# A change to a kernel

A Trainium2 kernel in raw Bass. Each change is traced through the code before it is run; then its result is given, and at the end why.

## The inputs

From the reference program:

~~~python
D_MODEL = 1024
BATCH = 1
SEQ = 256
DEPTH = 4
CHUNK = 64
N_MIXERS = 3
N_LAYERS_A = (DEPTH + 2) // 3
N_LAYERS_B = (DEPTH + 1) // 3
N_LAYERS_C = DEPTH // 3
RMS_EPS = 1e-6
N_MOD = 6
D_FF = -(-8 * D_MODEL // (3 * 256)) * 256
M_D_INNER = 2 * D_MODEL
M_HEAD_DIM = 64
M_HEADS = M_D_INNER // M_HEAD_DIM
M_GROUPS = 8
M_D_STATE = 128
M_D_CONV = 4
M_CONV_DIM = M_D_INNER + 2 * M_GROUPS * M_D_STATE
M_D_IN_PROJ = M_D_INNER + M_CONV_DIM + M_HEADS
R_HEAD_DIM = 64
R_HEADS = D_MODEL // R_HEAD_DIM
R_DECAY_LORA = max(32, int(round(1.8 * D_MODEL ** 0.5 / 32)) * 32)
R_AAA_LORA = max(32, int(round(1.8 * D_MODEL ** 0.5 / 32)) * 32)
R_GATE_LORA = max(32, int(round(0.6 * D_MODEL ** 0.8 / 32)) * 32)
R_GN_EPS = 64e-5
F_HEAD_DIM = 64
F_HEADS = D_MODEL // F_HEAD_DIM
Q_BLOCK = 128
kernel_name = 'hybrid_ssd_rwkv7_fox_adaln_trunk'
~~~

The reference program's inputs, by name, type and shape:

~~~text
x: float32 [1, 256, 1024]
c: float32 [1, 1024]
ada_w: float32 [4, 1024, 6144]
ada_b: float32 [4, 6144]
norm1_w: float32 [4, 1024]
norm2_w: float32 [4, 1024]
ffn_w1: float32 [4, 1024, 2816]
ffn_w3: float32 [4, 1024, 2816]
ffn_w2: float32 [4, 2816, 1024]
m_in_w: float32 [2, 1024, 6176]
m_conv_w: float32 [2, 4, 4096]
m_conv_b: float32 [2, 4096]
m_dt_bias: float32 [2, 32]
m_A_log: float32 [2, 32]
m_D: float32 [2, 32]
m_norm_w: float32 [2, 2048]
m_out_w: float32 [2, 2048, 1024]
r_mix: float32 [1, 6, 1024]
r_w_rkv: float32 [1, 3, 1024, 1024]
r_w0: float32 [1, 1024]
r_w1: float32 [1, 1024, 64]
r_w2: float32 [1, 64, 1024]
r_a0: float32 [1, 1024]
r_a1: float32 [1, 1024, 64]
r_a2: float32 [1, 64, 1024]
r_g1: float32 [1, 1024, 160]
r_g2: float32 [1, 160, 1024]
r_k_k: float32 [1, 1024]
r_k_a: float32 [1, 1024]
r_r_k: float32 [1, 16, 64]
r_lnx_w: float32 [1, 1024]
r_lnx_b: float32 [1, 1024]
r_out_w: float32 [1, 1024, 1024]
f_qkvf_w: float32 [1, 1024, 3088]
f_fgate_b: float32 [1, 16]
f_q_norm_w: float32 [1, 64]
f_k_norm_w: float32 [1, 64]
f_out_w: float32 [1, 1024, 1024]
~~~

## The kernel

This version passes the check below. Parts that the changes do not touch are left out, as marked.

~~~python
from contextlib import ExitStack
import math
import numpy as np
import concourse.bass as bass
from concourse import mybir
ALU = mybir.AluOpType
ACT = mybir.ActivationFunctionType
AX = mybir.AxisListType
F32 = mybir.dt.float32
F32R = mybir.dt.float32r
P = 128
D = 1024
S = 256
DEPTH = 4
KD = D // P
TT = S // P
NB = 512
DFF = 2816
KF = DFF // P
M_IN = 2048
M_KT = M_IN // P
# ... lines 22 to 36 left out
UNITS = 5
# ... lines 38 to 47 left out
NVEC = _at
NVT = -(-NVEC // P)
N_ROWS = 9
VEC_LAYOUT = {"c": "a d -> (a d)", "norm1_w": "a d -> (a d)", "norm2_w": "a d -> (a d)", "m_conv_w": "a b d -> (a b d)",
              "m_conv_b": "a d -> (a d)", "m_norm_w": "a d -> (a d)", "r_mix": "a b d -> (a b d)", "r_r_k": "a b d -> (a b d)"}
for _n in ("r_w0", "r_a0", "r_k_k", "r_k_a", "r_lnx_w", "r_lnx_b"):
    VEC_LAYOUT[_n] = "a d -> (a d)"
def vector_parts():
    out = []
    for name, n in VECTORS:
        r = 0
        while r < n:
            at = COL[name] + r
            m = min(n - r, P - at % P)
            out.append((name, r, m, at % P, at // P))
            r += m
    return out
def trunk(nc, t, out):
    with ExitStack() as ctx:
        def sb(name, shape):
            return ctx.enter_context(nc.sbuf_tensor(name, shape, F32))
        def sem(name):
            return ctx.enter_context(nc.semaphore(name))
        base = -(-nc.sbuf_base // 32) * 32
        ARENA = 25600
        arena = sb("arena", [P, ARENA])
        hT = sb("hT", [P, KD, S])
        assert nc.sbuf_base == base + 4 * (ARENA + KD * S)
        def part(name, off, *shape):
            return nc.alloc_sbuf_tensor_at(name, [P, *shape], F32R, offset=base + 4 * off)
        x = sb("x", [P, TT, D])
        ring = sb("ring", [P, RING, SLOT])
        gate = sb("gate", [P, 2, D])
        vcol = sb("vcol", [P, NVEC])
        mcol = sb("mcol", [P, 32])
        nsc = sb("nsc", [P, 2, KD])
        ident = sb("ident", [P, P])
# ... lines 85 to 87 left out
        after = sb("after", [P, P])
# ... lines 89 to 93 left out
        small = sb("small", [P, 8])
        epsc = sb("epsc", [P, 3])
        dskip = sb("dskip", [P, 2, M_KT])
        qkw = sb("qkw", [P, 2])
        rowb = sb("rowb", [P, 160])
        pend = sb("pend", [P, KD, NC])
        w_hi = ctx.enter_context(nc.sbuf_tensor("w_hi", [P, UNITS, UNIT], F32R))
        w_lo = ctx.enter_context(nc.sbuf_tensor("w_lo", [P, UNITS, UNIT], F32R))
# ... lines 102 to 105 left out
        g_hi = part("g_hi", 2048, KF, S)
        g_lo = part("g_lo", 7680, KF, S)
# ... lines 108 to 111 left out
        psum_acc = [ctx.enter_context(nc.psum_tensor(f"psum_acc{i}", [P, NB], F32)) for i in range(4)]
        psum_act = [ctx.enter_context(nc.psum_tensor(f"psum_act{i}", [P, NB], F32)) for i in range(2)]
        psum_dve = [ctx.enter_context(nc.psum_tensor(f"psum_dve{i}", [P, NB], F32)) for i in range(2)]
# ... lines 115 to 125 left out
        vrow = carve(8192, NVT, P)
        xn = carve(0, TT, D)
        gx = carve(13312, 3, NB)
# ... lines 129 to 136 left out
        zs = carve(15360, 2, NB)
# ... lines 138 to 140 left out
        fv = carve(4096, TT, D)
        fsq = carve(8192, 2, NB)
        frs = carve(9216, 2, NB)
# ... lines 144 to 163 left out
        r_hgS = sb("r_hgS", [P, 2, S])
        act_full, act_free = sem("act_bank_full"), sem("act_bank_free")
        dve_full, dve_free = sem("dve_bank_full"), sem("dve_bank_free")
        acc_full, acc_free = sem("acc_full"), sem("acc_free")
        act_step, dve_step, pool_step = sem("act_step"), sem("dve_step"), sem("pool_step")
        landed = [sem(f"slot_landed{i}") for i in range(RING)]
# ... lines 170 to 175 stand in the diff
        consts, vec_landed, x_landed, row_landed = sem("consts"), sem("vectors_landed"), sem("x_landed"), sem("rows_landed")
        cond_ready, mod_ready = sem("cond_ready"), sem("mod_ready")
        x_ready, rstd_ready, xn_ready = sem("x_ready"), sem("rstd_ready"), sem("xn_ready")
        wdt_landed = sem("narrow_weight_landed")
        dt_raw, dt_e, dt_done = sem("dt_raw"), sem("dt_e"), sem("dt_done")
        xbc_silu, seg_ready, decay_ready, gmat_ready = sem("xbc_silu"), sem("seg_ready"), sem("decay_ready"), sem("gmat_ready")
        z_ready, yz_ready, sq_ready, rs_ready, yn_ready = (sem("z_ready"), sem("yz_ready"), sem("sq_ready"),
                                                          sem("rs_ready"), sem("yn_ready"))
        yn_done = sem("yn_done")
        f_sq, f_rs, f_qk = sem("fox_sq"), sem("fox_rs"), sem("fox_qk_ready")
        f_max, f_exp, f_norm = sem("fox_max"), sem("fox_exp"), sem("fox_norm")
        xs_ready = sem("rwkv_xs_ready")
        r_v2a, r_a2v = sem("rwkv_dve_to_act"), sem("rwkv_act_to_dve")
        r_v2p, r_a2p, ns_ready = sem("rwkv_dve_to_pe"), sem("rwkv_act_to_pe"), sem("rwkv_ns_ready")
        out_landed = sem("out_landed")
# ... lines 191 to 204 left out
        def load_ada(l, i):
            m, k = divmod(i, 4)
            add(("ada", l, i), (slice(0, SLOT), t["ada_w"][l][256 * k:256 * k + 256, m * D:(m + 1) * D].rearrange(
                "(k p) n -> p k n", p=P), P, D))
        def load_cols(how, key, w, n0):
            how(key, (slice(0, SLOT), rows(w, n0, 256), P, 256))
        def load_down(how, key, w, i):
            how((*key, i), (slice(0, SLOT), w[256 * i:256 * i + 256, :].rearrange("(k p) n -> p k n", p=P), P, D))
        def load_ffn(l):
            pending = list(range(NADA)) if l + 1 < DEPTH else []
            for i in range(KF // 2):
                for m, w in enumerate(("ffn_w1", "ffn_w3")):
# ... lines 217 to 225 left out
        for l in range(DEPTH):
# ... lines 227 to 238 left out
            elif l % 3 == 1:
                add(("lora",), (slice(0, 512), rows(t["r_w1"][0], 0, LORA), P, LORA),
                    (slice(512, 1024), rows(t["r_a1"][0], 0, LORA), P, LORA),
                    (slice(1024, 2048), t["r_w2"][0], (0, 64), 0),
                    (slice(1024, 2048), t["r_a2"][0], (64, 128), 0))
                add(("g1",), (slice(0, 1280), rows(t["r_g1"][0], 0, LORA_G), P, LORA_G))
# ... lines 245 to 247 left out
                add(("g2",), (slice(0, 1024), t["r_g2"][0, 0:128], (0, 128), 0),
                    (slice(1024, 2048), t["r_g2"][0, 128:160], (0, 32), 0))
# ... lines 250 to 265 left out
        for n, parts in enumerate(loads):
            total[n % RING] += 16 * len(parts)
            arrive_at.append(total[n % RING])
        n_vec_dmas = len(vector_parts())
# ... lines 270 to 277 left out
        def _(pe):
# ... lines 279 to 308 left out
            def next_unit():
                u = count["unit"]
                count["unit"] += 1
                pe.wait_ge(split_ready, u + 1)
# ... lines 313 to 319 left out
            def down(key, nk, lhs, ready=None, splits=True):
                d = count["down"]
                count["down"] += 1
                if d:
                    pe.wait_ge(acc_free, 4 * d)
# ... lines 325 to 379 left out
            def columns(pieces):
# ... lines 381 to 385 left out
            def modulation_a(l):
                pe.wait_ge(ada_used, NADA * l + 8)
                columns((0, 1))
            def modulation_b(l):
                pe.wait_ge(ada_used, NADA * (l + 1))
                for m in (2, 5):
                    for nh in range(2):
                        b = open_bank("dve")
                        close_bank("dve", mm(b[:, :], ones[:, :], ada[:, m * D + nh * NB:m * D + (nh + 1) * NB]))
                columns((3, 4))
            norms = [0]
            def norm(l, which):
                note(("norm", l, which))
                for j in range(4):
                    who = ("act", "dve")[j % 2]
                    b = open_bank(who)
                    for u in range(2):
                        for tt in range(TT):
                            if j == 0 and u == 0:
                                pe.wait_ge(xn_ready, 2 * norms[0] + tt + 1)
# ... lines 406 to 411 left out
                else:
                    count["split norms"] = count.get("split norms", 0) + 1
                    pe.wait_ge(h_split, 4 * count["split norms"])
            def ffn(l):
# ... lines 416 to 419 left out
                down(("down2", l), KF, lambda k, tt: (g_hi[:, k, tt * P:(tt + 1) * P], g_lo[:, k, tt * P:(tt + 1) * P]),
                     lambda k: pe.wait_ge(g_split, KF // 2 * l + k // 2 + 1))
# ... lines 422 to 527 left out
            def rwkv():
# ... lines 529 to 596 left out
                for B in range(4):
                    def gram(q, lh, rh):
                        pr = slice(64 * q, 64 * q + 64)
                        b = open_bank("dve")
                        for i in range(2):
                            for tt in range(TT):
                                ts = slice(tt * P, (tt + 1) * P)
# ... lines 604 to 657 left out
                for c in range(NC):
                    tt, par = c // 2, c % 2
                    pr = slice(64 * par, 64 * par + 64)
                    cs = slice(c * CH, (c + 1) * CH)
                    if c:
                        read_out("dve", jobs["dve"])
                    for q in range(2):
                        qr = slice(64 * q, 64 * q + 64)
# ... lines 666 to 670 left out
                    for q in range(2):
                        qr = slice(64 * q, 64 * q + 64)
# ... lines 673 to 698 left out
                for j in range(4):
                    b = open_bank("dve")
                    close_bank("dve", mm(b[:, :], halves[:, :], arena[:, 12288 + NB * j:12288 + NB * (j + 1)]))
                for j in range(4):
                    pe.wait_ge(r_a2p, 4 + j + 1)
                    b = open_bank("act")
                    close_bank("act", mm(b[:, :], halves[:, :], arena[:, NB * j:NB * (j + 1)]))
                n = arrive(pe, ("g2",))
                for j in range(4):
                    b = open_bank("dve")
                    for u in range(2):
                        cc = slice((2 * j + u) * P, (2 * j + u + 1) * P)
                        mm(b[:, u * S:(u + 1) * S], slot(n)[:, 0:1024][:, cc], r_hgS[:, 0, :], True, False)
                        last = mm(b[:, u * S:(u + 1) * S], slot(n)[0:32, 1024:2048][:, cc], r_hgS[0:32, 1, :], False, True)
                    close_bank("dve", last)
# ... lines 714 to 728 stand in the diff
                    rwkv()
                else:
                    fox()
                if l == 0:
                    modulation_b(0)
                norm(l, 1)
# ... lines 735 to 750 stand in the diff
            def give(ins):
                job[0] += 1
                ins.then_inc(dve_free, 1)
                dve.wait_ge(dve_free, job[0])
            def flat(v):
                return v.rearrange("p a b -> p (a b)")
            def col(name, i, n=1):
                return vcol[:, COL[name] + i:COL[name] + i + n]
            def wide(name, i, n=KD):
                return col(name, i, n).unsqueeze(2).broadcast_to([P, n, S])
            def adaln(l, i):
                n = arrive(dve, ("ada", l, i))
                m, k4 = divmod(i, 4)
                if i == 0 or i == 8:
                    dve.wait_ge(ada_bias, 16 * (l + 1))
                for k in range(2):
                    for hf in range(2):
                        o = ada[:, m * D + hf * NB:m * D + (hf + 1) * NB]
# ... lines 769 to 775 stand in the diff
                            dve.wait_ge(dve_step, counts["dve_step"] - (1 - k if hf == 0 else 1))
                release[n] = (ada_used, NADA * l + i + 1)
            at = {"load": 0, "unit": 0}
            keys = list(key_of)
            def stream(until):
                if not rwkv_done[0]:
                    until = min(until, before_rwkv)
                while at["load"] < len(loads):
                    n = at["load"]
                    if n in unit_of:
                        while at["unit"] < unit_of[n] + 2:
                            u = at["unit"]
                            if u >= until:
                                return
                            dve.wait_ge(hi_ready, u + 1)
                            raw = unit_view(n, u - unit_of[n])
                            o = w_lo[:, u % UNITS, :]
# ... lines 793 to 799 stand in the diff
                        if u_next(n) > until:
                            return
                        adaln(*keys[n][1:])
                    at["load"] += 1
            def u_next(n):
                while n < len(loads) and n not in unit_of:
# ... lines 806 to 808 left out
            def modulation_a(l):
                b = take()
                give(V.tensor_copy(mcol[:, 0:16], b[:, 0:16]))
                tell(V.scalar_tensor_tensor(out=nsc[:, 0, :], in0=mcol[:, 8:16], scalar=1.0,
                                            in1=col("norm1_w", l * KD, KD), op0=ALU.add, op1=ALU.mult), mod_ready)
            def modulation_b(l):
                for g in range(2):
                    for nh in range(2):
                        b = take()
                        give(V.tensor_scalar(gate[:, g, nh * NB:(nh + 1) * NB], b[:, :], 1.0, None, ALU.add))
                b = take()
                give(V.tensor_copy(mcol[:, 16:32], b[:, 0:16]))
                tell(V.scalar_tensor_tensor(out=nsc[:, 1, :], in0=mcol[:, 24:32], scalar=1.0,
                                            in1=col("norm2_w", l * KD, KD), op0=ALU.add, op1=ALU.mult), mod_ready)
            norms = [0]
            split_norms = [0]
# ... lines 825 to 832 stand in the diff
                        b = take()
                        for u in range(2):
                            k = 2 * j + u
                            ins = V.tensor_scalar(hT[:, k, :], b[:, u * S:(u + 1) * S], nsc[:, which, k:k + 1],
                                                  mcol[:, 16 * which + k:16 * which + k + 1], ALU.mult, ALU.add)
                            give(ins) if u else tell(ins)
                        if splits:
                            tell(V.tensor_copy(flat(h_hi2[which][:, 2 * j:2 * j + 2, :]), flat(hT[:, 2 * j:2 * j + 2, :])))
                    elif splits:
                        dve.wait_ge(h_hi_ready, 2 * split_norms[0] + j // 2 + 1)
                    if splits:
                        v = slice(2 * j, 2 * j + 2)
                        tell(V.tensor_tensor(flat(h_lo[:, v, :]), flat(hT[:, v, :]), flat(h_hi2[which][:, v, :]).bitcast(F32), ALU.subtract), h_split)
                if splits:
                    split_norms[0] += 1
            def split_narrow(i, width):
                dve.wait_ge(wdt_landed, 16 * i)
                tell(V.tensor_copy(wn_hi[:, :, 0:width], wnar[:, :, 0:width]))
                tell(V.tensor_tensor(wn_lo[:, :, 0:width], wnar[:, :, 0:width], wn_hi[:, :, 0:width].bitcast(F32), ALU.subtract), wn_split)
            res = [0]
            def residual(g):
                for tt in range(TT):
                    for nh in range(2):
                        b = psum_acc[2 * tt + nh]
                        dve.wait_ge(acc_full, 4 * res[0] + 2 * tt + nh + 1)
                        tell(V.tensor_tensor(b[:, :], b[:, :], gate[:, g, nh * NB:(nh + 1) * NB], ALU.mult))
                        xs = x[:, tt, nh * NB:(nh + 1) * NB]
                        tell(V.tensor_tensor(xs, xs, b[:, :], ALU.add), acc_free)
                res[0] += 1
            def ffn(l):
                f0 = first_unit("up", l, 0, 0)
# ... lines 864 to 870 stand in the diff
                    b = take()
                    dve.wait_ge(act_free, mark[("ffn", l)][0] + i + 1)
                    give(V.tensor_tensor(gx[:, i % 3, :], gx[:, i % 3, :], b[:, :], ALU.mult))
                    if i:
                        low(i - 1)
                low(KF // 2 - 1)
                stream(first_unit("down2", l, 0) + KF + UNITS - 1)
                residual(1)
            def mamba(o):
# ... lines 880 to 885 stand in the diff
                for j in range(16):
                    stream(f0 + 2 * j + UNITS)
                    b = take()
                    for tap in range(4):
                        sft = 3 - (3 - tap)
                        for u in range(2):
                            c = 2 * j + u
                            w = col("m_conv_w", o * 128 + (3 - tap) * 32 + c)
                            if tap == 0:
                                ins = V.tensor_scalar(xbcT[:, c, :], b[:, u * S:(u + 1) * S], w, col("m_conv_b", o * 32 + c),
                                                      ALU.mult, ALU.add)
                            else:
                                ins = V.scalar_tensor_tensor(out=xbcT[:, c, sft:S], in0=b[:, u * S:(u + 1) * S - sft], scalar=w,
                                                             in1=xbcT[:, c, sft:S], op0=ALU.mult, op1=ALU.add)
                            give(ins) if (tap == 3 and u == 1) else tell(ins)
                dve.wait_ge(dt_e, o + 1 if o == 0 else 3)
                tell(V.scalar_tensor_tensor(out=dtv[:, 3], in0=dtv[:, 0], scalar=0.0, in1=dtv[:, 2], op0=ALU.max, op1=ALU.add))
                tell(V.scalar_tensor_tensor(out=dtv[:, 4], in0=dtv[:, 3], scalar=-1.0,
                                            in1=rowb[:, 64 + o * 32:96 + o * 32].unsqueeze(1).broadcast_to([P, TT, M_H]),
                                            op0=ALU.mult, op1=ALU.mult))
                for j in range(8):
                    b = take()
                    for tt in range(TT):
                        ins = V.tensor_tensor(xd[:, tt, 256 * j:256 * j + 256].rearrange("p (h d) -> p h d", h=4),
                                              b[:, tt * 256:(tt + 1) * 256].rearrange("p (h d) -> p h d", h=4),
                                              dtv[:, 3, tt, 4 * j:4 * j + 4].unsqueeze(2).broadcast_to([P, 4, HD]), ALU.mult)
                        give(ins) if tt else tell(ins)
# ... lines 913 to 916 left out
                def seg(h):
                    for tt in range(TT):
                        tell(V.tensor_scalar(segw[:, h % 2, tt, :], after[:, :], dtv[:, 4, tt, h:h + 1], None, ALU.mult),
                             seg_ready if tt else dve_step)
                def pair_out(p):
                    b = take()
                    give(V.scalar_tensor_tensor(out=xbcT[:, p, :], in0=xbcT[:, p, :], scalar=dskip[:, o, p:p + 1],
# ... lines 924 to 935 left out
                for g in range(M_G):
                    stream(f0 + 32 + 2 * g + UNITS)
                    dve.wait_ge(act_free, mark[("z", o)][0] + g + 1)
                    tell(V.tensor_tensor(flat(xbcT[:, 2 * g:2 * g + 2, :]), flat(xbcT[:, 2 * g:2 * g + 2, :]), zs[:, g % 2, :], ALU.mult), yz_ready)
                for g in range(M_G):
                    dve.wait_ge(rs_ready, M_G * o + g + 1)
                    for u in range(2):
                        c = 2 * g + u
                        tell(V.scalar_tensor_tensor(out=xbcT[:, c, :], in0=xbcT[:, c, :], scalar=col("m_norm_w", o * 16 + c),
                                                    in1=rsm[:, g % 2, :], op0=ALU.mult, op1=ALU.mult), yn_done if u else dve_step)
                    v = slice(2 * g, 2 * g + 2)
                    tell(V.tensor_copy(flat(y_hi[:, v, :]), flat(xbcT[:, v, :])))
                    tell(V.tensor_tensor(flat(y_lo[:, v, :]), flat(xbcT[:, v, :]), flat(y_hi[:, v, :]).bitcast(F32), ALU.subtract), yn_ready)
                stream(first_unit("mout", o, 0) + M_KT + UNITS - 1)
            def fox():
                f0 = first_unit("qkv", 0)
                split_narrow(2, R_H)
                stream(f0 + UNITS)
                b = take()
                give(V.tensor_tensor(ffv[:, 0], b[:, 0:TT * R_H].rearrange("p (t h) -> p t h", t=TT),
                                     rowb[:, 128:144].unsqueeze(1).broadcast_to([P, TT, R_H]), ALU.add))
                dve.wait_ge(dt_e, 2)
                tell(V.scalar_tensor_tensor(out=ffv[:, 3], in0=ffv[:, 0], scalar=0.0, in1=ffv[:, 2], op0=ALU.min, op1=ALU.subtract))
                for i in range(8):
                    stream(f0 + 2 * i + 2 + UNITS)
# ... lines 961 to 963 left out
                    tell(V.scalar_tensor_tensor(out=v, in0=v, scalar=qkw[:, m:m + 1], in1=frs[:, i % 2, :], op0=ALU.mult, op1=ALU.mult), f_qk)
                for i in range(4):
                    stream(f0 + 16 + 2 * i + UNITS)
# ... lines 967 to 973 left out
                def normalise(h):
                    dve.wait_ge(f_exp, h + 1)
                    tell(V.reciprocal(fst[:, 3, :, h], fst[:, 2, :, h]))
                    for blk, r in enumerate((slice(0, P), slice(P, 384))):
                        tell(V.tensor_scalar(flg[:, h % 4, r], flg[:, h % 4, r], fst[:, 3, blk, h:h + 1], None, ALU.mult), f_norm if blk else dve_step)
                seg(0)
                seg(1)
                for h in range(R_H + 4):
                    if h < R_H:
# ... lines 983 to 985 left out
                        for blk, r in enumerate((slice(0, P), slice(P, 384))):
                            ins = V.tensor_tensor_reduce(flg[:, h % 4, r], b[:, r], neg[:, r], 1.0, -3e38, ALU.add, ALU.max,
                                                         fst[:, 0, blk, h:h + 1])
                            give(ins) if blk else tell(ins)
# ... lines 990 to 1000 left out
            def rwkv():
# ... lines 1002 to 1009 left out
                for n, (mi, buf) in enumerate(zip((3, 4, 5, 0, 1, 2), (r_xsA, r_xsB) * 3)):
                    if waits[n]:
                        dve.wait_ge(act_full, waits[n])
                    for k in range(KD):
                        tell(V.scalar_tensor_tensor(out=buf[:, k, :], in0=r_dx[:, k, :], scalar=col("r_mix", mi * KD + k),
                                                    in1=hT[:, k, :], op0=ALU.mult, op1=ALU.add), xs_ready if k == KD - 1 else dve_step)
# ... lines 1016 to 1022 left out
                tell(V.tensor_tensor(r_s[:, :, :], r_dx[:, :, :], r_s[:, :, :], ALU.subtract), r_v2a)
# ... lines 1024 to 1048 left out
                def diag(src, par):
                    pr = slice(64 * par, 64 * par + 64)
                    return src[pr].rearrange("p (i t) d -> p i t d", i=2)[:, :, :, 64 * par:64 * par + 64]
                def ns(B, q, lv, s=ns_ready):
                    tell(V.tensor_tensor(wk[q][1][:, :, :], wk[q][0][:, :, :], level[:, lv, :].unsqueeze(1).broadcast_to([P, 4, P]), ALU.mult), ns_ready)
                eye = ident[:, :].unsqueeze(1).broadcast_to([P, 4, P])
                for B in range(4):
                    for q in range(2):
# ... lines 1057 to 1059 left out
                        for par in range(2):
                            pr = slice(64 * par, 64 * par + 64)
                            ms = upto_c[pr, 64 * par:64 * par + 64].unsqueeze(1).unsqueeze(1).broadcast_to([64, 2, 2, 64])
                            ins = V.tensor_tensor(own(r_Arb, B, q, pr), diag(blocks(b), par), ms, ALU.mult)
                            give(ins) if par else tell(ins)
                        for m, ms in enumerate((before_c, upto_c)):
# ... lines 1066 to 1075 left out
                    for lv in range(1, 6):
                        for q in range(2):
# ... lines 1078 to 1084 left out
                            else:
                                if B == 3 and q == 1:
                                    tell(V.memset(r_S[:, :, :], 0.0))
                                for par in range(2):
                                    pr = slice(64 * par, 64 * par + 64)
                                    ins = V.tensor_tensor(own(r_XT4, B, q, pr), diag(wk[q][3], par), diag(blocks(b), par), ALU.add)
                                    give(ins) if par else tell(ins)
                dve.wait_ge(act_free, mark["chunks"][0])
                for c in range(NC):
                    tt, par = c // 2, c % 2
                    pr = slice(64 * par, 64 * par + 64)
                    cs = slice(c * CH, (c + 1) * CH)
# ... lines 1097 to 1101 left out
                    for q in range(2):
                        b = take()
                        qr = slice(64 * q, 64 * q + 64)
                        give(V.tensor_tensor(r_k[qr, :, cs], r_k[qr, :, cs], heads8(b, qr), ALU.add))
                    b = take()
                    give(V.tensor_tensor(r_k[:, :, cs], r_k[:, :, cs], heads8(b, slice(0, P)), ALU.add))
# ... lines 1108 to 1115 left out
                for j in range(4):
                    dve.wait_ge(r_a2v, 8 + j)
                    v = flat(r_k[:, 2 * j:2 * j + 2, :])
                    tell(V.tensor_tensor(v, v, flat(r_dx[:, 2 * j:2 * j + 2, :]), ALU.mult))
                    for u in range(2):
                        k = 2 * j + u
                        tell(V.tensor_scalar(r_k[:, k, :], r_k[:, k, :], col("r_lnx_w", k), col("r_lnx_b", k), ALU.mult, ALU.add))
# ... lines 1123 to 1137 stand in the diff
                    rwkv()
                    rwkv_done[0] = True
                else:
                    fox()
                if l == 0:
                    modulation_b(0)
                residual(0)
                norm(l, 1)
# ... lines 1146 to 1152 stand in the diff
            counts = {}
            job = [0]
            def tell(ins, s=act_step):
                counts[s.name] = counts.get(s.name, 0) + 1
                ins.then_inc(s, 1)
                act.wait_ge(s, counts[s.name])
# ... lines 1159 to 1161 left out
            def give(ins):
                job[0] += 1
                ins.then_inc(act_free, 1)
                act.wait_ge(act_free, job[0])
            def flat(v):
                return v.rearrange("p a b -> p (a b)")
            def col(name, i):
                return vcol[:, COL[name] + i:COL[name] + i + 1]
# ... lines 1170 to 1172 left out
            def stream(until):
                if not rwkv_done[0]:
                    until = min(until, before_rwkv)
                while at[0] < min(until, n_units[0]):
                    u = at[0]
                    n = split_loads[u // 2]
                    if u % 2 == 0:
                        act.wait_ge(landed[n % RING], arrive_at[n])
                    if u >= UNITS:
                        act.wait_ge(*unit_release[u - UNITS])
                    o = w_hi[:, u % UNITS, :]
                    raw = unit_view(n, u % 2)
                    if len(raw.shape) == 3:
                        o = o.rearrange("p (k c) -> p k c", k=KD)
                    tell(A(o, raw, ACT.Copy), hi_ready)
                    at[0] += 1
            norms = [0]
# ... lines 1190 to 1201 stand in the diff
                    for u in range(2):
                        k = 2 * j + u
                        ins = A(hT[:, k, :], b[:, u * S:(u + 1) * S], ACT.Identity, scale=nsc[:, which, k:k + 1],
                                bias=mcol[:, 16 * which + k:16 * which + k + 1])
                        give(ins) if u else tell(ins)
                    if (l, which) != (1, 0):
                        tell(A(flat(h_hi2[which][:, 2 * j:2 * j + 2, :]), flat(hT[:, 2 * j:2 * j + 2, :]), ACT.Copy), h_hi_ready)
                norms[0] += 1
            def ffn(l):
                f0 = first_unit("up", l, 0, 0)
                def high(i):
                    act.wait_ge(dve_free, mark[("ffn", l)][1] + i + 1)
                    tell(A(flat(g_hi[:, 2 * i:2 * i + 2, :]), gx[:, i % 3, :], ACT.Copy), g_hi_ready)
                for i in range(KF // 2):
                    stream(f0 + 4 * i + UNITS)
                    b = take()
                    if i >= 3:
                        act.wait_ge(g_split, KF // 2 * l + i - 2)
                    give(A(gx[:, i % 3, :], b[:, :], ACT.Silu))
                    stream(f0 + 4 * i + 2 + UNITS)
# ... lines 1222 to 1224 left out
                stream(first_unit("down2", l, 0) + KF + UNITS - 1)
            def log1p_exp(v):
                tell(A(v[:, 1], v[:, 0], ACT.Abs))
                tell(A(v[:, 2], v[:, 1], ACT.Exp, scale=-1.0))
                tell(A(v[:, 2], v[:, 2], ACT.Ln, bias=epsc[:, 2:3]), dt_e)
            def mamba(o):
                f0 = first_unit("xbc", o, 0)
                stream(f0 + UNITS)
# ... lines 1233 to 1239 stand in the diff
                for h in range(M_H):
                    b = take()
                    if h >= 3:
                        act.wait_ge(gmat_ready, M_H * o + h - 2)
                    give(A(dec[:, h % 3, :], b[:, 0:384], ACT.Exp))
                for g in range(M_G + 1):
                    if g < M_G:
                        stream(f0 + 32 + 2 * g + UNITS)
# ... lines 1248 to 1252 left out
                        give(A(zs[:, g % 2, :], b[:, :], ACT.Silu))
                    if g:
                        act.wait_ge(yz_ready, M_G * o + g)
                        tell(A(flat(sqz[:, 2 * g - 2:2 * g, :]), flat(xbcT[:, 2 * g - 2:2 * g, :]), ACT.Square), sq_ready)
                for g in range(M_G):
# ... lines 1258 to 1260 left out
                    give(A(rsm[:, g % 2, :], b[:, 0:256], ACT.Ln, scale=1.0 / 256, bias=epsc[:, 0:1]))
                    tell(A(rsm[:, g % 2, :], rsm[:, g % 2, :], ACT.Exp, scale=-0.5), rs_ready)
                stream(first_unit("mout", o, 0) + M_KT + UNITS - 1)
            def fox():
                f0 = first_unit("qkv", 0)
                stream(f0 + UNITS)
                act.wait_ge(dve_free, mark["fox"][1] + 1)
                log1p_exp(ffv)
                def project(i):
                    b = take()
                    m, j = i // 4, i % 4
                    tell(A(fsq[:, i % 2, :], b[:, :], ACT.Square), f_sq)
                    give(A(flat(fqk[:, m, 2 * j:2 * j + 2, :]), b[:, :], ACT.Copy))
                def inv_rms(i):
# ... lines 1275 to 1277 left out
                    give(A(frs[:, i % 2, :], b[:, :], ACT.Ln, scale=1.0 / HD, bias=epsc[:, 0:1]))
                    tell(A(frs[:, i % 2, :], frs[:, i % 2, :], ACT.Exp, scale=-0.5), f_rs)
                for i in range(8):
                    stream(f0 + 2 * i + UNITS)
                    project(i)
                    stream(f0 + 2 * i + 2 + UNITS)
# ... lines 1284 to 1286 left out
                stream(f0 + 24 + UNITS - 1)
                d0 = mark["foxhead"][1]
                for h in range(R_H + 2):
                    if h < R_H:
                        act.wait_ge(f_max, h + 1)
                        for blk, r in enumerate((slice(0, P), slice(P, 384))):
                            tell(A(flg[:, h % 4, r], flg[:, h % 4, r], ACT.Exp, bias=fst[:, 1, blk, h:h + 1],
                                   accum_out=fst[:, 2, blk, h:h + 1]), f_exp if blk else act_step)
# ... lines 1295 to 1301 left out
                stream(first_unit("fout", 0) + KD + UNITS - 1)
            def rwkv():
# ... lines 1304 to 1310 left out
                for m, (dst, w) in enumerate(((r_s, "r_w0"), (r_a, "r_a0"))):
                    for j in range(4):
                        b = take()
                        for u in range(2):
                            k = 2 * j + u
                            ins = A(dst[:, k, :], b[:, u * S:(u + 1) * S], ACT.Sigmoid, bias=col(w, k))
                            give(ins) if u else tell(ins)
                for dst in (r_r, r_v):
                    for j in range(4):
                        b = take()
                        give(A(flat(dst[:, 2 * j:2 * j + 2, :]), b[:, :], ACT.Copy))
                def tokens(dst):
                    for j in range(4):
                        b = take()
                        give(A(dst[:, :, 256 * j:256 * j + 256], b[:, :].rearrange("p (t d) -> p t d", t=TT), ACT.Copy))
                tokens(r_vt)
                act.wait_ge(r_v2a, 1)
                for j in range(4):
                    tell(A(flat(r_xsB[:, 2 * j:2 * j + 2, :]), flat(r_xsA[:, 2 * j:2 * j + 2, :]), ACT.Square), r_a2p)
                for j in range(4):
                    b = take()
                    ins = A(flat(r_xsB[:, 2 * j:2 * j + 2, :]), b[:, :], ACT.Sqrt)
                    give(ins)
                    tell(A(small[:, 6:7], epsc[:, 2:3], ACT.Copy), r_a2v)
                act.wait_ge(r_v2a, 2)
                tell(A(flat(r_s), flat(r_s), ACT.Exp, scale=-E_HALF), r_a2v)
                act.wait_ge(r_v2a, 3)
                tell(A(flat(r_xsB), flat(r_dx), ACT.Exp, scale=E_HALF), r_a2v)
                tell(A(flat(r_dx), flat(r_dx), ACT.Exp, scale=-E_HALF), r_a2v)
                tokens(r_bt)
                tokens(r_kt)
                for B in range(4):
                    for q in range(2):
# ... lines 1344 to 1347 left out
                        qr = slice(64 * q, 64 * q + 64)
# ... lines 1349 to 1353 left out
                for c in range(NC):
                    pr = slice(64 * (c % 2), 64 * (c % 2) + 64)
# ... lines 1356 to 1358 left out
                for j in range(4):
                    act.wait_ge(dve_free, mark["gn"][1] + j + 1)
                    tell(A(flat(r_dx[:, 2 * j:2 * j + 2, :]), flat(r_k[:, 2 * j:2 * j + 2, :]), ACT.Square), r_a2p)
                for j in range(4):
                    b = take()
# ... lines 1364 to 1377 stand in the diff
                    mamba(l // 3)
                elif l % 3 == 1:
                    rwkv()
                    rwkv_done[0] = True
                else:
# ... lines 1383 to 1386 left out
        def _(pool):
            G = nc.gpsimd
            n = [0]
            def done(ins):
                n[0] += 1
                ins.then_inc(pool_step, 1)
# ... lines 1393 to 1417 stand in the diff
            done(G.memset(upto[:, :], 1.0))
            select(upto[:, 0:256], [[1, 256]], 0, -1)
            select(upto[:, 256:384], [[1, P]], 0, -1)
            done(G.memset(after[:, :], 1.0))
            select(after[:, :], [[-1, P]], -1, 1)
            done(G.memset(neg[:, :], 0.0))
            select(neg[:, 0:P], [[-1, P]], 0, 1, NEG)
            select(neg[:, 256:384], [[-1, P]], 0, 1, NEG)
            done(G.memset(epsc[:, 0:1], EPS))
            done(G.memset(epsc[:, 1:2], R_GN_EPS))
            done(G.memset(epsc[:, 2:3], 1.0))
            for m, dlt in ((before_c, -1), (upto_c, 0)):
                done(G.tensor_copy(m[:, :], halves[:, :]))
                select(m[:, :], [[1, P]], dlt, -1)
            for lv in range(6):
                s = 1 << lv
                done(G.memset(level[:, lv, :], 0.0))
                v = level[:, lv, :].rearrange("p (b r) -> p b r", r=2 * s)[:, :, 0:s]
                done(G.memset(v, 1.0))
                select(v, [[-2 * s, P // (2 * s)], [0, s]], -s, 1)
                select(v, [[2 * s, P // (2 * s)], [0, s]], 2 * s - 1, -1)
            G.memset(small[:, 6:8], 0.0).then_inc(consts, 1)
            for l in range(1, DEPTH):
                pool.wait_ge(acc_free, 8 * l - 4)
                if l == 1:
                    pool.dma_start(wnar[:, :, 0:R_H], t["f_qkvf_w"][0][:, 3 * D:].rearrange("(k p) n -> p k n", p=P)).then_inc(wdt_landed, 16)
                if l == 3:
                    pool.dma_start(wnar[:, :, :], t["m_in_w"][1][:, M_IN + M_XBC:].rearrange("(k p) n -> p k n", p=P)).then_inc(wdt_landed, 16)
                done(G.memset(ada[:, :], 0.0))
                pool.dma_start(ada[0:1, :], t["ada_b"][l:l + 1, :]).then_inc(ada_bias, 16)
        @block.sync
        def _(sp):
            sp.dma_start(x[:, :, :], t["x"][0].rearrange("(t p) d -> p t d", p=P)).then_inc(x_landed, 16)
            for n, parts in enumerate(loads):
                if n >= RING:
                    sp.wait_ge(*release[n - RING])
                for cols, src, who, w in parts:
                    if isinstance(who, tuple):
                        dst = slot(n)[who[0]:who[1], cols]
                    else:
                        dst = slot(n)[:, cols].rearrange("p (k c) -> p k c", c=w)
                    sp.dma_start(dst, src).then_inc(landed[n % RING], 16)
            sp.wait_ge(acc_free, 8 * DEPTH)
            sp.dma_start(out[0].rearrange("(t p) d -> p t d", p=P), x[:, :, :]).then_inc(out_landed, 16)
            sp.wait_ge(out_landed, 16)
_OUTS = [((1, S, D), 'float32')]
def kernel(**inputs):
# ... lines 1465 to 1475 left out
    for i, (shape, dtype) in enumerate(_OUTS):
# ... lines 1477 to 1481 left out
~~~

## The check

Each version is built for the chip and then run in the instruction-level simulator with its race detector on. The run must end, and the outputs must be finite and agree with the reference within bounds. A version can fail by a data race, a semaphore race, a deadlock, NaN or inf, wrong values, a read of memory that it has not written, or a refusal by the build. The simulator fills memory that was never written with NaN and refuses most reads of bytes that still belong to an earlier tile.

## Change 1, to the kernel above

~~~diff
--- before.py
+++ after.py
@@ -170,6 +170,7 @@
         ada_used, unit_used, raw_used = sem("ada_slot_used"), sem("unit_used"), sem("raw_slot_used")
         hi_ready, split_ready = sem("unit_hi_ready"), sem("unit_split_ready")
         h_hi_ready, h_split, g_hi_ready, g_split = sem("h_hi_ready"), sem("h_split"), sem("g_hi_ready"), sem("g_split")
+        ident_ready = sem("identity_ready")
         wn_split = sem("narrow_weight_split")
         ada_zero, ada_bias = sem("ada_zeroed"), sem("ada_bias_landed")
         mixer_done = sem("mixer_done")
@@ -714,15 +715,20 @@
                 freed(("g2",), "dve")
                 j0 = jobs["dve"]
                 down(("rout",), KD, lambda k, tt: r_k[:, k, tt * P:(tt + 1) * P], lambda k: read_out("dve", j0 - 3 + k // 2), False)
-            pe.wait_ge(consts, 1)
+            pe.wait_ge(ident_ready, 1)
             pe.wait_ge(vec_landed, 16 * n_vec_dmas)
             for v in range(NVT):
                 r = min(P, NVEC - v * P)
                 b = open_bank("act")
                 close_bank("act", tr(b[:, 0:r], vrow[0:r, v, :], r))
+            pe.wait_ge(consts, 1)
             modulation_a(0)
             for l in range(DEPTH):
+                if l == 1:
+                    modulation_b(l)
                 norm(l, 0)
+                if l > 1:
+                    modulation_b(l)
                 if l % 3 == 0:
                     mamba(l // 3)
                 elif l % 3 == 1:
@@ -735,16 +741,16 @@
                 ffn(l)
                 if l + 1 < DEPTH:
                     modulation_a(l + 1)
-                    modulation_b(l + 1)
         @block.vector
         def _(dve):
             V = nc.vector
             counts = {}
             job = [0]
-            def tell(ins, s=dve_step):
+            def tell(ins, s=dve_step, hold=True):
                 counts[s.name] = counts.get(s.name, 0) + 1
                 ins.then_inc(s, 1)
-                dve.wait_ge(s, counts[s.name])
+                if hold:
+                    dve.wait_ge(s, counts[s.name])
             def take():
                 dve.wait_ge(dve_full, job[0] + 1)
                 return psum_dve[job[0] % 2]
@@ -769,7 +775,7 @@
                         ins = V.scalar_tensor_tensor(out=o, in0=slot(n)[:, k * D + hf * NB:k * D + (hf + 1) * NB],
                                                      scalar=col("c", 2 * k4 + k), in1=o, op0=ALU.mult, op1=ALU.add)
                         if k == 1 and hf == 1:
-                            tell(ins, ada_used)
+                            tell(ins, ada_used, hold=False)
                         else:
                             counts["dve_step"] = counts.get("dve_step", 0) + 1
                             ins.then_inc(dve_step, 1)
@@ -793,7 +799,7 @@
                             hi = w_hi[:, u % UNITS, :].bitcast(F32)
                             if len(raw.shape) == 3:
                                 o, hi = (v.rearrange("p (k c) -> p k c", k=KD) for v in (o, hi))
-                            tell(V.tensor_tensor(o, raw, hi, ALU.subtract), split_ready)
+                            tell(V.tensor_tensor(o, raw, hi, ALU.subtract), split_ready, hold=False)
                             at["unit"] += 1
                         release[n] = (split_ready, unit_of[n] + 2)
                     elif keys[n][0] == "ada":
@@ -825,8 +831,8 @@
             def norm(l, which):
                 norms[0] += 1
                 splits = (l, which) != (1, 0)
-                dve.wait_ge(rstd_ready, norms[0])
                 for tt in range(TT):
+                    dve.wait_ge(rstd_ready, 2 * norms[0] - 1 + tt)
                     tell(V.tensor_scalar(xn[:, tt, :], x[:, tt, :], small[:, 4 + tt:5 + tt], None, ALU.mult), xn_ready)
                 for j in range(4):
                     if j % 2:
@@ -864,7 +870,7 @@
                 def low(i):
                     v = slice(2 * i, 2 * i + 2)
                     dve.wait_ge(g_hi_ready, KF // 2 * l + i + 1)
-                    tell(V.tensor_tensor(flat(g_lo[:, v, :]), gx[:, i % 3, :], flat(g_hi[:, v, :]).bitcast(F32), ALU.subtract), g_split)
+                    tell(V.tensor_tensor(flat(g_lo[:, v, :]), gx[:, i % 3, :], flat(g_hi[:, v, :]).bitcast(F32), ALU.subtract), g_split, hold=False)
                 stream(f0 + UNITS)
                 for i in range(KF // 2):
                     stream(f0 + 4 * i + 2 + UNITS)
@@ -880,6 +886,8 @@
                 f0 = first_unit("xbc", o, 0)
                 split_narrow(1 if o == 0 else 3, M_H)
                 stream(f0 + UNITS)
+                if o == 0:
+                    dve.wait_ge(consts, 1)
                 b = take()
                 give(V.tensor_tensor(dtv[:, 0], b[:, 0:TT * M_H].rearrange("p (t h) -> p t h", t=TT),
                                      rowb[:, o * 32:o * 32 + 32].unsqueeze(1).broadcast_to([P, TT, M_H]), ALU.add))
@@ -1123,15 +1131,17 @@
                     tell(V.tensor_tensor(v, v, flat(r_v[:, 2 * j:2 * j + 2, :]), ALU.add))
                     b = take()
                     give(V.tensor_tensor(v, v, b[:, :], ALU.mult))
-            dve.wait_ge(cond_ready, 1)
             dve.wait_ge(row_landed, 16 * N_ROWS)
             tell(V.tensor_scalar(qkw[:, 0:1], qkw[:, 0:1], HD ** -0.5, None, ALU.mult))
-            dve.wait_ge(ada_bias, 16)
-            dve.wait_ge(consts, 1)
+            dve.wait_ge(cond_ready, 1)
             stream(0)
             modulation_a(0)
             for l in range(DEPTH):
+                if l == 1:
+                    modulation_b(l)
                 norm(l, 0)
+                if l > 1:
+                    modulation_b(l)
                 if l % 3 == 0:
                     mamba(l // 3)
                 elif l % 3 == 1:
@@ -1146,7 +1156,6 @@
                 ffn(l)
                 if l + 1 < DEPTH:
                     modulation_a(l + 1)
-                    modulation_b(l + 1)
         @block.scalar
         def _(act):
             A = nc.scalar.activation
@@ -1190,12 +1199,15 @@
             def norm(l, which):
                 if norms[0] == 0:
                     act.wait_ge(x_landed, 16)
-                else:
-                    act.wait_ge(acc_free, 4 * norms[0])
                 for tt in range(TT):
-                    tell(A(xn[:, tt, :], x[:, tt, :], ACT.Square, accum_out=small[:, tt:tt + 1]))
-                tell(A(small[:, 2:4], small[:, 0:2], ACT.Ln, scale=1.0 / D, bias=epsc[:, 0:1]))
-                tell(A(small[:, 4:6], small[:, 2:4], ACT.Exp, scale=-0.5), rstd_ready)
+                    for nh in range(2):
+                        if norms[0]:
+                            act.wait_ge(acc_free, 4 * norms[0] - 3 + 2 * tt + nh)
+                        r = slice(nh * NB, (nh + 1) * NB)
+                        tell(A(xn[:, tt, r], x[:, tt, r], ACT.Square, accum_out=small[:, nh:nh + 1]))
+                    tell(A(small[:, 2:3], small[:, 0:1], ACT.Identity, bias=small[:, 1:2]))
+                    tell(A(small[:, 3:4], small[:, 2:3], ACT.Ln, scale=1.0 / D, bias=epsc[:, 0:1]))
+                    tell(A(small[:, 4 + tt:5 + tt], small[:, 3:4], ACT.Exp, scale=-0.5), rstd_ready)
                 act.wait_ge(mod_ready, 1 if norms[0] == 0 else 2 * l + 2)
                 for j in (0, 2):
                     b = take()
@@ -1233,7 +1245,7 @@
                 act.wait_ge(dve_free, mark[("mamba", o)][1] + 1)
                 log1p_exp(dtv)
                 for j in range(16):
-                    stream(f0 + 2 * j + UNITS)
+                    stream(f0 + 2 * j + 2 + UNITS)
                     act.wait_ge(dve_free, mark[("conv", o)][1] + j + 1)
                     v = flat(xbcT[:, 2 * j:2 * j + 2, :])
                     tell(A(v, v, ACT.Silu), xbc_silu)
@@ -1364,14 +1376,27 @@
                     v = flat(r_dx[:, 2 * j:2 * j + 2, :])
                     give(A(v, b[:, :], ACT.Ln, scale=1.0 / HD, bias=epsc[:, 1:2]))
                     tell(A(v, v, ACT.Exp, scale=-0.5), r_a2v)
+            for name, r, m, p0, tile in vector_parts():
+                src = t[name].rearrange(VEC_LAYOUT[name]).rearrange("(r p) -> r p", p=P)
+                act.dma_start(vrow[p0:p0 + m, tile, :], src[r:r + m, :]).then_inc(vec_landed, 16)
+            for i, (dst, src) in enumerate((
+                    (rowb[:, 0:64], t["m_dt_bias"].rearrange("a h -> (a h)").partition_broadcast(P)),
+                    (rowb[:, 64:128], t["m_A_log"].rearrange("a h -> (a h)").partition_broadcast(P)),
+                    (rowb[:, 128:144], t["f_fgate_b"].rearrange("a h -> (a h)").partition_broadcast(P)),
+                    (qkw[0:64, 0:1], t["f_q_norm_w"].rearrange("a h -> h a")), (qkw[64:128, 0:1], t["f_q_norm_w"].rearrange("a h -> h a")),
+                    (qkw[0:64, 1:2], t["f_k_norm_w"].rearrange("a h -> h a")), (qkw[64:128, 1:2], t["f_k_norm_w"].rearrange("a h -> h a")),
+                    (dskip[0:64, :, :].rearrange("p a b -> p (a b)"), t["m_D"].rearrange("a (c two) -> two (a c)", two=2)[0].partition_broadcast(64)),
+                    (dskip[64:128, :, :].rearrange("p a b -> p (a b)"), t["m_D"].rearrange("a (c two) -> two (a c)", two=2)[1].partition_broadcast(64)))):
+                with nc.allow_non_contiguous_dma(reason="a few columns"):
+                    act.dma_start(dst, src).then_inc(row_landed, 16)
             for v in range(NVT):
                 b = take()
                 r = min(P, NVEC - v * P)
                 give(A(vcol[:, v * P:v * P + r], b[:, 0:r], ACT.Copy))
-            act.wait_ge(consts, 1)
+            tell(A(vcol[:, 0:KD], vcol[:, 0:KD], ACT.Silu), cond_ready)
             act.wait_ge(row_landed, 16 * N_ROWS)
             tell(A(rowb[:, 64:128], rowb[:, 64:128], ACT.Exp))
-            tell(A(vcol[:, 0:KD], vcol[:, 0:KD], ACT.Silu), cond_ready)
+            act.wait_ge(consts, 1)
             for l in range(DEPTH):
                 norm(l, 0)
                 if l % 3 == 0:
@@ -1393,25 +1418,13 @@
                 pool.wait_ge(pool_step, n[0])
             def select(v, pattern, base, mult, fill=0.0, op=ALU.is_ge):
                 done(G.affine_select(out=v, in_=v, compare_op=op, fill=fill, base=base, pattern=pattern, channel_multiplier=mult))
-            for name, r, m, p0, tile in vector_parts():
-                src = t[name].rearrange(VEC_LAYOUT[name]).rearrange("(r p) -> r p", p=P)
-                pool.dma_start(vrow[p0:p0 + m, tile, :], src[r:r + m, :]).then_inc(vec_landed, 16)
-            for i, (dst, src) in enumerate((
-                    (rowb[:, 0:64], t["m_dt_bias"].rearrange("a h -> (a h)").partition_broadcast(P)),
-                    (rowb[:, 64:128], t["m_A_log"].rearrange("a h -> (a h)").partition_broadcast(P)),
-                    (rowb[:, 128:144], t["f_fgate_b"].rearrange("a h -> (a h)").partition_broadcast(P)),
-                    (qkw[0:64, 0:1], t["f_q_norm_w"].rearrange("a h -> h a")), (qkw[64:128, 0:1], t["f_q_norm_w"].rearrange("a h -> h a")),
-                    (qkw[0:64, 1:2], t["f_k_norm_w"].rearrange("a h -> h a")), (qkw[64:128, 1:2], t["f_k_norm_w"].rearrange("a h -> h a")),
-                    (dskip[0:64, :, :].rearrange("p a b -> p (a b)"), t["m_D"].rearrange("a (c two) -> two (a c)", two=2)[0].partition_broadcast(64)),
-                    (dskip[64:128, :, :].rearrange("p a b -> p (a b)"), t["m_D"].rearrange("a (c two) -> two (a c)", two=2)[1].partition_broadcast(64)))):
-                with nc.allow_non_contiguous_dma(reason="a few columns"):
-                    pool.dma_start(dst, src).then_inc(row_landed, 16)
+            done(G.memset(ident[:, :], 0.0))
+            G.affine_select(out=ident[:, :], in_=ident[:, :], compare_op=ALU.not_equal, fill=1.0, base=0,
+                            pattern=[[-1, P]], channel_multiplier=1).then_inc(ident_ready, 1)
             done(G.memset(ada[:, :], 0.0))
             pool.dma_start(ada[0:1, :], t["ada_b"][0:1, :]).then_inc(ada_bias, 16)
             pool.dma_start(wnar[:, :, :], t["m_in_w"][0][:, M_IN + M_XBC:].rearrange("(k p) n -> p k n", p=P)).then_inc(wdt_landed, 16)
             done(G.memset(ones[:, :], 1.0))
-            done(G.memset(ident[:, :], 0.0))
-            select(ident[:, :], [[-1, P]], 0, 1, 1.0, ALU.not_equal)
             done(G.memset(halves[:, :], 0.0))
             done(G.memset(halves[0:64, 0:64], 1.0))
             done(G.memset(halves[64:128, 64:128], 1.0))
~~~

### Trace

1. The hunks, in order.
- New semaphore `ident_ready`.
- PE: transposes wait on `ident_ready`, and `consts` is waited for later. `modulation_b(l)` moves before `norm(1, 0)`, or after `norm(l, 0)` for l > 1.
- DVE `tell` gains `hold`. `hold=False` is used in `adaln` (`ada_used`, buffer `ada`), in `stream` (`split_ready`, `w_lo`) and in `low` (`g_split`, `g_lo`).
- DVE norm waits `rstd_ready` per tt. Mamba waits `consts`. The preamble is reordered and `ada_bias` and `consts` waits are dropped. `modulation_b` moves as on PE.
- ACT norm sums x per half as `acc_free` grows, through `small` columns 0 to 5. The conv stream runs one step further.
- The vector and row DMAs move from Pool to ACT, with waits reordered. Pool builds `ident` first.

2. Identity. Pool does `done(G.memset(ident...))`, which waits `pool_step`, then the `affine_select` increments `ident_ready` once. PE waits for 1 before the first `tr`. The select is the only incrementer, and the next Pool instruction touches `ada`. The order is closed.

3. Moved DMAs. ACT issues the `vrow` loads on `vec_landed`, and PE waits `16 * n_vec_dmas`, the full sum. Nine row DMAs are counted by `16 * N_ROWS` with N_ROWS = 9, waited for by ACT before the `rowb` Exp and by DVE before `qkw`. All are plain copies, which the Trainium skill's DMA page allows from ACT. DVE reads `vcol` after `cond_ready`, whose Silu follows all the vcol copies. Pool's ada bias is still awaited inside `adaln` at i == 0.

4. ACT norm. For tt = 0, halves write `small[:, 0:1]` and `small[:, 1:2]`, Identity puts their sum in column 2, Ln goes to 3 and Exp to 4. Each is a held `tell`. For norms[0] = 1 the waits are `acc_free` 2, ... starting from 4 - 3 + 0 = 1, then 2, 3 and 4, matching the residual's order 2 * tt + nh + 1. `rstd_ready` reaches 2 per norm, and DVE asks 2 * 1 - 1 = 1, then 2 in the first norm. The values agree. Whether `xn` at arena 0 overlays an operand that PE still reads for tt = 1 depends on left-out carve lines for the mixers, so nothing is concluded there.

5. `low(i)` with no hold. `g_lo[:, v]` is read by PE after `g_split`. `gx[:, i % 3]` is rewritten by ACT only after `g_split` reaches KF/2 * l + i - 2; for i = 3 that is 1, the completion of low(0). This closes. For split units, `w_lo[:, u % 5]` is consumed by PE after `split_ready` u + 1, and ACT takes the paired slot only after `unit_release[u - UNITS]`; DVE then waits `hi_ready`. That chain orders the next write behind the old one.

6. `adaln` with no hold. Does anything on DVE order the last op of one call before its reader in the next? The four ops of call i are (k, hf) = (0,0), (0,1), (1,0), (1,1), each reading and writing `o`, the hf half of `ada` for m. Let dve_step be 0 before call i = 0.
- (0,0): count 1, then waits 0.
- (0,1): count 2, then waits 1.
- (1,0): count 3, then waits 3.
- (1,1): increments `ada_used` to 1, and nothing waits.

7. Call i = 1, `divmod(1, 4)` gives m = 0, so the same two halves are used.
- `arrive` waits for the next slot's `landed`, which depends on SP, not on the `ada_used` of call 0.
- (0,0) reads half 0, written by op (1,0) and covered by the wait for 3. It makes the count 4, then waits 4 - 1 = 3, already met.
- (0,1) reads and writes half 1 as `in1=o` and `out=o`. Its last writer is the unheld (1,1) of call 0.
No DVE wait is reached only after that writer completes. Before the change, `dve.wait_ge(ada_used, 1)` in `tell` supplied it.

8. Does queue order suffice? The Trainium skill, in VectorE: DVE Perf Modes, says that the DRAIN is no data-visibility fence and that a same-engine read-after-write needs a semaphore, though it also measured one intervening DVE op as removing the stale read. Here one op, (0,0), stands between, so the silicon value may be right. The detector is a different matter: the passing code waits `counts - 1` after (0,1) precisely so that (1,0) follows the completed (0,0) with one op between. The accesses at step 7 have no such edge. They recur for i = 2, 3, in `stream(0)`.

9. `mod_ready`. Increments are a(0) = 1, b(0) = 2, a(1) = 3, b(1) = 4, a(2) = 5. ACT's line in norm stays `2 * l + 2`. For norm(1, 0) it wants 4, which b(1), placed before the norm, supplies. For norm(2, 0) it wants 6, but `modulation_b(2)` now follows `norm(2, 0)` on DVE.

10. Can DVE leave norm(2, 0) without ACT? At j = 0 with `splits` true it waits `h_hi_ready` for 2 * 3 + 0 + 1 = 7. Split norms (0,0), (0,1), (1,1) gave 6, and only ACT increments it, after its own `mod_ready` wait. ACT waits for DVE and DVE for ACT: a cycle at layer 2.

11. Moved `modulation_b` and buffers: Pool refills `ada` for layer l + 1 at `acc_free` 8l + 4, after the mixer of l, behind PE's reads. No further fault is seen there.

12. Ranking. Two faults stand. The missing order on the hf = 1 half of `ada` is met within the first two `adaln` calls of layer 0; the cycle on `mod_ready` and `h_hi_ready` comes only at layer 2. The forecast is that the race detector objects first, with the deadlock as the outcome if it accepts DVE queue order.

Verdict before the run: it fails with a data race (chance of passing: 3 in 100).

### Result

The version failed with a data race.

~~~text
RaceCondition: Single-core race (core 0)
READ(arena) without proper synchronization with prior op WRITE(arena) which is DVE instruction #5, but this READ is only synchronized with DVE instructions through #4.
Prior Instruction I-12935 : DVE TensorScalarPtr wait:S[dve_step]>=4 out=[dt.float32@arena_set+19968:[[25600, 128], [1, 512]]] in=[dt.float32@ring_set+1536:[[6144, 128], [1, 512]], dt.float32@vcol_set+1:[[528, 128], [1, 1]], dt.float32@arena_set+19968:[[25600, 128], [1, 512]]] op0=AluOpType.mult reverse0=False op1=AluOpType.add reverse1=False apply_transpose=False is_tensor_scalar_addr=False is_scalar_tensor_tensor=True is_tensor_tensor_scan=False negate_second_output=False  update:S[ada_slot_used]++1
Current Instruction I-12939 : DVE TensorScalarPtr wait:S[dve_step]>=4 out=[dt.float32@arena_set+19968:[[25600, 128], [1, 512]]] in=[dt.float32@ring_set+2560:[[6144, 128], [1, 512]], dt.float32@vcol_set+2:[[528, 128], [1, 1]], dt.float32@arena_set+19968:[[25600, 128], [1, 512]]] op0=AluOpType.mult reverse0=False op1=AluOpType.add reverse1=False apply_transpose=False is_tensor_scalar_addr=False is_scalar_tensor_tensor=True is_tensor_tensor_scan=False negate_second_output=False  update:S[dve_step]++1
~~~

## Trying a fix

Steps 6 and 7 found this race: I-12935 is the unheld (1,1) op of call 0, DVE #5, and I-12939 is op (0,1) of call 1, both on arena+19968 and synchronized only through #4. The new wait precedes that reader. Steps 9 and 10 found the `mod_ready` cycle; ACT must ask `2 * l + 1 + which`.

~~~diff
--- before.py
+++ after.py
@@ -772,4 +772,6 @@
                 for k in range(2):
                     for hf in range(2):
+                        if i and k == 0 and hf == 1:
+                            dve.wait_ge(ada_used, NADA * l + i)
                         o = ada[:, m * D + hf * NB:m * D + (hf + 1) * NB]
                         ins = V.scalar_tensor_tensor(out=o, in0=slot(n)[:, k * D + hf * NB:k * D + (hf + 1) * NB],
@@ -1209,5 +1211,5 @@
                     tell(A(small[:, 3:4], small[:, 2:3], ACT.Ln, scale=1.0 / D, bias=epsc[:, 0:1]))
                     tell(A(small[:, 4 + tt:5 + tt], small[:, 3:4], ACT.Exp, scale=-0.5), rstd_ready)
-                act.wait_ge(mod_ready, 1 if norms[0] == 0 else 2 * l + 2)
+                act.wait_ge(mod_ready, 2 * l + 1 + which)
                 for j in (0, 2):
                     b = take()
~~~

Before call i touches half 1, `ada_used` has counted i calls of the layer, so the unheld writer is complete; the hold stays off. The `mod_ready` waits become 1, 2, 3, 4, 5, 6, 7, 8, each supplied before its norm, which removes the cycle at layer 2. The main risk is the early Square into `xn`, at arena 0, while PE may still read mixer operands for a later bank; their places are left out. Chance of passing: 77 in 100.

The patched version passed the check.

The run confirms that the patched version passes the check; it was not run on a chip. The patch cures both faults and keeps every `hold=False`. At i = 4 it orders a little more than needed, since (0,1) then touches another block; that overlap is given up. No run tested the `mod_ready` hunk alone. The forecast's doubt about `xn` rests on left-out lines.

## Why change 1 failed

The rule comes from the message, and the Trainium skill's VectorE page agrees: with no explicit drain between, a same-engine read on VectorE needs a semaphore edge to its writer. Before the change, the wait inside `tell` supplied that edge at the end of each `adaln` call.

The second rule is that a wait may ask only for increments whose producers can run before it. Before the change, both modulations of a layer preceded its first norm, from layer 1 on.

On a chip, (0,0) stands between the pair, and the VectorE page measured that one intervening DVE op removes the stale read. Harm is therefore unlikely, but those measurements used other instructions, and this pair was not run.

The trace in hindsight. The forecast was right, and steps 6 and 7 decided it. Step 6's "Let dve_step be 0" is a supposed base: the `qkw` `tell` makes it 1, so every `dve_step` count and wait in steps 6 and 7 is one higher, as `S[dve_step]>=4` shows.

Step 1's "sums x per half" is loose: ACT sums the squares of x. Step 4's "the waits are `acc_free` 2" is loose too: the values are 1, 2, 3, 4, as its next words give. Step 4 also leaves the `xn` overlay open, and step 5's unit chain rests on the left-out lines that set `unit_release`; the pass settles both for the checker only.

The cycle of steps 9 and 10 holds by the code, but no run reached it. The patched version asks for 5 at `norm(2, 0)`, which `modulation_a(2)` supplies.

To carry over. When a same-engine wait is removed after a write, find the next instruction that reads those bytes, in the following call too, and recount whether any remaining semaphore wait covers the writer. When a producer moves behind a consumer, recount the consumer's wait as well.
